# A change to a kernel

A Trainium2 kernel in raw Bass. Each change is traced through the code before it is run; then its result is given, and at the end why.

## The inputs

From the reference program:

~~~python
D_MODEL = 1024
BATCH = 1
SEQ = 512
DEPTH = 1
DEC_BATCH = 8
DEC_SEQ = 1
PAST_LEN = 1024
PAGE_SIZE = 128
N_META = 16
N_HEADS = 8
HEAD_DIM = 64
ATTN_WIDTH = N_HEADS * HEAD_DIM
N_IDX_HEADS = 8
IDX_DIM = 64
TOPK_MAX = 256
N_BUCKETS = 32
MAX_DISTANCE = 128
POOL_WINDOWS = (2, 4, 8, 16)
POOL_GROUPS = 4
POOL_WIDTH = D_MODEL // 2
POOL_GROUP_DIM = POOL_WIDTH // POOL_GROUPS
POOL_STATE = 15
N_EXPERTS = 32
TOP_EXPERTS = 4
D_EXPERT = D_MODEL
SWIGLU_LIMIT = 7.0
SWIGLU_ALPHA = 1.702
MOE_BLOCK = 64
Q_BLOCK = 128
EPS = 1e-6
SEG_WIDTHS = (ATTN_WIDTH, ATTN_WIDTH, ATTN_WIDTH, N_IDX_HEADS * IDX_DIM, IDX_DIM, N_IDX_HEADS, POOL_WIDTH, D_MODEL, D_MODEL)
IN_WIDTH = sum(SEG_WIDTHS)
kernel_name = 'dsa_pool_moe_hybrid_step'
_drawn_inputs = setup_inputs
def setup_inputs(seed: int = 0) -> dict:
    key = jax.random.key(seed)
    ks = jax.random.split(key, 24)
    f32 = jnp.float32
    n_pages = PAST_LEN // PAGE_SIZE
    n_used = DEC_BATCH * n_pages
    n_pool = n_used + n_used // 4
    def nrm(k, shape, scale):
        return jax.random.normal(k, shape, f32) * scale
    return {
        'x_prompt': nrm(ks[0], (BATCH, SEQ, D_MODEL), 1.0),
        'x_sample': nrm(ks[1], (DEC_BATCH, DEC_SEQ, D_MODEL), 1.0),
        'cache_k': nrm(ks[2], (DEPTH, n_pool, PAGE_SIZE, N_HEADS, HEAD_DIM), 1.0),
        'cache_v': nrm(ks[3], (DEPTH, n_pool, PAGE_SIZE, N_HEADS, HEAD_DIM), 1.0),
        'cache_kidx': nrm(ks[4], (DEPTH, n_pool, PAGE_SIZE, IDX_DIM), 1.0),
        'state_pool': nrm(ks[5], (DEPTH, DEC_BATCH, POOL_STATE, POOL_WIDTH), 1.0),
        'page_table': jax.random.permutation(ks[6], n_pool)[:n_used].reshape(DEC_BATCH, n_pages).astype(jnp.int32),
        'meta_tokens': nrm(ks[7], (N_META, D_MODEL), 1.0),
        'rel_bias': nrm(ks[8], (N_BUCKETS, N_HEADS), 0.5),
        'g_mix': 1.0 + nrm(ks[9], (DEPTH, D_MODEL), 0.05),
        'w_in': nrm(ks[10], (DEPTH, D_MODEL, IN_WIDTH), D_MODEL ** -0.5),
        'w_pool_mix': nrm(ks[11], (DEPTH, POOL_GROUPS, POOL_GROUP_DIM, POOL_GROUP_DIM), POOL_GROUP_DIM ** -0.5),
        'pool_scale': 1.0 + nrm(ks[12], (DEPTH, POOL_WIDTH), 0.05),
        'w_br_attn': nrm(ks[13], (DEPTH, ATTN_WIDTH, D_MODEL), ATTN_WIDTH ** -0.5),
        'w_br_pool': nrm(ks[14], (DEPTH, POOL_WIDTH, D_MODEL), POOL_WIDTH ** -0.5),
        'w_out': nrm(ks[15], (DEPTH, D_MODEL, D_MODEL), D_MODEL ** -0.5),
        'g_ffn': 1.0 + nrm(ks[16], (DEPTH, D_MODEL), 0.05),
        'w_router': nrm(ks[17], (DEPTH, D_MODEL, N_EXPERTS), D_MODEL ** -0.5),
        'b_router': nrm(ks[18], (DEPTH, N_EXPERTS), 0.01),
        'w_gate_up': nrm(ks[19], (DEPTH, N_EXPERTS, D_MODEL, 2 * D_EXPERT), D_MODEL ** -0.5),
        'b_gate_up': nrm(ks[20], (DEPTH, N_EXPERTS, 2 * D_EXPERT), 0.01),
        'w_down': nrm(ks[21], (DEPTH, N_EXPERTS, D_EXPERT, D_MODEL), D_EXPERT ** -0.5),
        'b_down': nrm(ks[22], (DEPTH, N_EXPERTS, D_MODEL), 0.01),
        'g_final': 1.0 + nrm(ks[23], (D_MODEL,), 0.05),
    }
def setup_inputs(seed=0):
    import zlib
    import numpy as np
    out = dict(_drawn_inputs(seed))
    spreads = {}
    factors = {'b_gate_up': 8.0, 'b_down': 8.0}
    for name, (base, spread) in spreads.items():
        noise = np.random.default_rng([zlib.crc32(name.encode()), seed]).standard_normal(out[name].shape)
        drawn = base * np.exp(spread * noise) if base else spread * noise
        out[name] = jnp.asarray(drawn.astype(out[name].dtype))
    for name, factor in factors.items():
        out[name] = (out[name] * factor).astype(out[name].dtype)
    return out
~~~

## The kernel

This version passes the check below. Parts that the changes do not touch are left out, as marked.

~~~python
from contextlib import ExitStack
import concourse.bass as bass
import numpy as np
from concourse import mybir
F32 = mybir.dt.float32
BF16 = mybir.dt.bfloat16
I32 = mybir.dt.int32
U32 = mybir.dt.uint32
ALU = mybir.AluOpType
ACT = mybir.ActivationFunctionType
AX = mybir.AxisListType
POOL = mybir.EngineType.Pool
SP = mybir.EngineType.SP
P = 128
D = 1024
KD = D // P
META, SEQ, NS = 16, 512, 8
NP_ = META + SEQ
NT = NP_ + NS
HALF = NT // 2
NQ = NT - META
HQ = NQ // 2
NTILE = 5
# ... lines 24 to 34 left out
NE, TOPE = 32, 4
CAP = 96
SLOTS = 128
GRP = 32
PASSES = -(-NQ // CAP)
SELS = NE + 1
ROUNDS = 3
SEG = 512
# ... lines 43 to 48 left out
RING = 4096
KEYS = [META + P * (t + 1) for t in range(QT)]
TROWS = [P, P, P, P, NS]
# ... lines 52 to 55 left out
def build_step(nc, xT, xnat, consts, g_mix, w_mt, w_v, w_mix, pool_scale, w_bra, w_brp, w_out,
# ... lines 57 to 60 left out
    with ctx:
        def sb(name, shape, dt=F32):
            return ctx.enter_context(nc.sbuf_tensor(name, shape, dt))
# ... lines 64 to 67 left out
        y_acc = dram("y_acc", (NQ + CAP, D))
        h_rows = dram("h_rows", (NQ + CAP, D))
        wi_row = dram("wi_row", (NS, H))
        W6 = sb("weight_ring", [P, 6 * RING])
        X1 = sb("region_x1", [P, KD * NT])
        X2 = sb("region_x2", [P, KD * NT])
        KI = sb("region_ki", [P, NT])
        WR = sb("region_w", [P, 4 * 1024])
# ... lines 76 to 83 left out
        mq = sb("mq", [2, 32])[:, :]
        mq4 = sb("mq4", [2, P])[:, :]
        dnew = sb("dnew", [32, 2, 32])[:, :, :]
        bias_new = sb("bias_new", [P, 1])[:, :]
        idx_i = [sb(f"idx_i{n}", [P, 1], I32) for n in range(2)]
        cnt_i = sb("cnt_i", [1, 8], I32)
        pt_sb = sb("pt_sb", [1, NS * NPAGE], I32)
        choices = sb("choices", [P, NTILE * SELS * 3])
        with ExitStack() as early:
            HR, QK, QI, VN = [early.enter_context(nc.sbuf_tensor(name, [P, n], F32)) for name, n in
# ... lines 94 to 99 stand in the diff
            n = int(np.prod(shape))
            v = region[:, at:at + n]
            names = "abcd"[:len(shape)]
            if len(shape) == 1:
                return v
            return v.rearrange(f"p ({' '.join(names)}) -> p {' '.join(names)}", **dict(zip(names[1:], shape[1:])))
        def slot(n):
            return n * RING
        ident = cst[:, C_ID:C_ID + P]
        tri = cst[:, C_TRI:C_TRI + P]
        iota96 = cst[:, C_IOTA:C_IOTA + CAP]
        iota_e = cst[:, C_EXP:C_EXP + NE]
# ... lines 112 to 169 left out
        gfin = part(WR, D, D)
# ... lines 171 to 174 left out
        rt_g = part(WR, 3648, NTILE, NE)
        rt_e = part(WR, 3808, NTILE, 8)
        rt_w = part(WR, 3848, NTILE, TOPE)
        rt_br = part(WR, 3872, NE)
        rt_cnt = part(WR, 3904, NE)
# ... lines 180 to 187 stand in the diff
        b_rows = part(XR, 2176 + 8 * SEG, ROUNDS * SEG)
        b_wide = part(XR, 2176 + 11 * SEG, ROUNDS, SEG)
        hTe = part(XR, 1280, KD, CAP)
        iota_b = part(XR, 2048, SLOTS)
        gate_t = [part(XR, 2176 + 4 * SEG * n, SEG) for n in range(2)]
# ... lines 193 to 200 stand in the diff
        psc_sb = small(8, 4)
        wi_nat = small(12, 40).rearrange("p (t h) -> p t h", h=H)
        wcol = small(52)
# ... lines 204 to 209 left out
        rms2 = small(194, 5)
        eps_t = small(200)
        sum4 = small(201, 5)
        gcol = [small(206 + n) for n in range(2)]
        spare = small(208)
        unused = [small(209 + n) for n in range(2)]
        top_v = part(WR, 3936, NTILE, 8)
        top_i = part(WR, 3976, NTILE, 8).bitcast(U32)
        PS = ctx.enter_context(nc.psum_tensor("PS", [P, 8, 512], F32))
        PSF = PS[:, :, :].rearrange("p a b -> p (a b)")
        def bank(n, w=512, at=0):
            return PSF[:, 512 * n + at:512 * n + at + w]
        PB = [PS[:, 0:2, :], PS[:, 2:4, :]]
        GB = [PS[:, 2 * n:2 * n + 2, :] for n in range(4)]
        AB = [PSF[:, 4 * 512:6 * 512], PSF[:, 6 * 512:8 * 512]]
        SB_ = [PSF[:, 0:1024], PSF[:, 6 * 512:8 * 512]]
        PTB = [bank(2), bank(3)]
        RX = bank(1)
        SS = PS[:, 4:6, :]
        PTR = [PSF[32 * n:32 * n + META, 5 * 512:5 * 512 + P] for n in range(2)]
        L_g = [bank(4, 256), bank(5, 256)]
        L_n = [bank(6, 1)[0:32], bank(7, 1)[0:32]]
        O_g = [bank(5), bank(6)]
        AO = [bank(4), bank(5)]
# ... lines 234 to 247 stand in the diff
        kv_full = [sem(f"kv_full{n}") for n in range(2)]
        r_full = [sem(f"ring_full{n}") for n in range(6)]
        gath = [sem(f"gathered{n}") for n in range(2)]
        x_full = [sem(f"x_full{n}") for n in range(4)]
        yf_full = [sem(f"yf_full{n}") for n in range(NTILE)]
        scat = [sem(f"scattered{n}") for n in range(2)]
# ... lines 254 to 275 left out
        def _(sp):
# ... lines 277 to 360 left out
            for t in range(NTILE):
                sp.dma_start(xn(t)[0:TROWS[t]], xnat[t * P:t * P + TROWS[t]]).then_inc(S["xn_in"], 16)
# ... lines 363 to 366 left out
            sp.dma_start(gfin, g_final.partition_broadcast(P)).then_inc(S["late_in"], 16)
            sp.dma_start(rt_br, b_router.partition_broadcast(P)).then_inc(S["late_in"], 16)
            for n, t in enumerate(WO_ORDER):
                sp.wait_ge(S["dve_taken"], KD + n + 1)
                sp.dma_start(y_acc[t * P:t * P + TROWS[t]], xn(t)[0:TROWS[t]]).then_inc(S["acc_init"], 16)
                sp.wait_ge(S["hf_done"], n + 1)
                sp.dma_start(h_rows[t * P:t * P + TROWS[t]], hf(t)[0:TROWS[t]]).then_inc(S["acc_init"], 16)
            for c in range(2):
# ... lines 375 to 381 stand in the diff
                with sp.Fori(first, NE) as e:
                    sp.wait_ge(S["round_done"], (b * NE + e - 1) * ROUNDS + 1)
                    ring_load(0, e)
                    sp.wait_ge(S["round_done"], (b * NE + e - 1) * ROUNDS + 2)
                    ring_load(2, e)
                    sp.wait_ge(S["round_done"], (b * NE + e - 1) * ROUNDS + 3)
                    ring_load(1, e)
                    ring_load(3, e)
                    sp.wait_ge(S["b_wide_done"], b * NE + e)
                    bias_load(e)
                    for c in range(2):
                        sp.wait_ge(S["down_done"], (b * NE + e - 1) * 2 + c + 1)
                        ring_load(4 + c, e)
# ... lines 395 to 409 stand in the diff
            n = [0]
            po.memset(ones[:, :], 1.0).then_inc(S["ones_set"], 1)
            po.memset(eps_t, EPS).then_inc(S["eps_set"], 1)
# ... lines 413 to 489 left out
            for i, (t, h) in enumerate(HEADS):
# ... lines 491 to 495 left out
                back = 512 - META - P * t
# ... lines 497 to 500 left out
            link(po, po.memset(zrow[0:CAP], 0.0), "po_step", n)
            for a in range(2):
                po.dma_start(y_acc[NQ:NQ + CAP, 512 * a:512 * a + 512], zrow[0:CAP]).then_inc(scat[a], 16)
                po.wait_ge(scat[a], 16)
                po.dma_start(h_rows[NQ:NQ + CAP, 512 * a:512 * a + 512], zrow[0:CAP]).then_inc(S["zero_rows"], 16)
            po.wait_ge(S["zero_rows"], 32)
            po.wait_ge(S["acc_init"], 16 * 2 * NTILE)
            def gather(b, e, u):
                po.wait_ge(S["idx_ready"], b * SELS + e + 1)
                po.sem_inc(S["pool_may"], 1)
# ... lines 511 to 537 stand in the diff
        def _(act):
            def take(j, dst, src, func=ACT.Copy, scale=1.0):
                act.wait_ge(S["proj_done"], j + 1)
                return nc.scalar.activation(dst, src, func, scale=scale)
# ... lines 542 to 547 left out
            for k in range(KD):
                if k % 2 == 0:
                    act.wait_ge(x_full[k // 2], 16)
                act.activation(sq[:, k, :], x_in[:, k, :], ACT.Square).then_inc(S["sq_done"], 1)
# ... lines 552 to 612 left out
            def pt_out(i):
# ... lines 614 to 619 left out
                rest, out = (PTR[i % 2], pt_r[i % 4]) if t == 3 else (PTB[i % 2][:, full:full + P], pt[i % 4][:, full:full + P])
# ... lines 621 to 625 left out
            for i, (t, h) in enumerate(HEADS):
                w = KEYS[t]
                act.wait_ge(S["lgp_done"], i + 1)
                act.activation(lg[i % 4][:, 0:w], lg[i % 4][:, 0:w], ACT.Exp, bias=nmax[:, i:i + 1], scale=-1.0,
                               accum_out=esum[:, i:i + 1]).then_inc(S["exp_done"], 1)
# ... lines 631 to 644 left out
            for n, t in enumerate(WO_ORDER):
# ... lines 646 to 650 left out
                act.activation(hf(t)[0:r], xn(t)[0:r], ACT.Square, accum_out=rms[0:r, t:t + 1]).then_inc(S["row_ms"], 1)
                act.wait_ge(S["row_ms"], 2 * n + 1)
                act.activation(rms[0:r, t:t + 1], rms[0:r, t:t + 1], ACT.Sqrt, bias=eps_t[0:r], scale=1.0 / D).then_inc(S["row_ms"], 1)
# ... lines 654 to 657 left out
            act.activation(rt_w, rt_w, ACT.Exp).then_inc(S["sel_ready"], 1)
            def hTe_out(n):
# ... lines 660 to 698 stand in the diff
        def _(pe):
            used = [0]
# ... lines 701 to 1010 left out
            def pick(n, e, u):
                pe.wait_ge(S["cmp_ready"], n)
                for t in range(NTILE):
                    mm = pe.matmul(bank(6, 6, 400 + 8 * u), cmpm[u][:, t, :], gx[:, t, bass.ds(e, 1), :].rearrange("p a x -> p (a x)"),
                                   start=(t == 0), stop=(t == NTILE - 1))
                mm.then_inc(S["slot_ready"], 1)
            def pick_rows_first():
                pe.wait_ge(S["cmp_ready"], 1)
# ... lines 1019 to 1024 stand in the diff
                for t in range(NTILE):
                    mm = pe.matmul(bank(RANK, 3, 200), cmpm[0][:, t, :], gx[:, t, 0, 3:6], start=(t == 0), stop=(t == NTILE - 1))
                mm.then_inc(S["gate_picked"], 1)
            def turn_rows(n, half, u):
                pe.wait_ge(gath[u], half * 16)
                for k in range(KD):
                    mm = pe.transpose(bank(5 + k // 4, CAP, CAP * (k % 4)), xg[u][0:CAP, P * k:P * k + P], ident[0:CAP, 0:CAP])
                mm.then_inc(S["xt_ready"], 1)
            def weights(c):
                return W6[:, slot(c):slot(c + 1)].rearrange("p (k x) -> p k x", k=KD)
            w_dn = W6[:, slot(4):slot(6)].rearrange("p (k x) -> p k x", k=KD)
            def gu_round(out, units, ks=range(KD)):
                for k in ks:
                    for j, (c, g) in enumerate(units):
                        mm = pe.matmul(out[GRP * j:GRP * j + GRP], hTe[:, k, GRP * g:GRP * g + GRP], weights(c)[:, k, :], start=(k == 0), stop=(k == KD - 1))
                if k == KD - 1:
                    mm.then_inc(S["round_done"], 1)
            def down_wide(ks):
                for k in ks:
                    for j, (q, g) in enumerate(((0, 0), (0, 1), (0, 2), (1, 2))):
                        pe.matmul(bank(3)[GRP * j:GRP * j + GRP], actT[:, k, GRP * g:GRP * g + GRP], w_dn[:, k, 512 * q:512 * q + 512],
                                  start=(k == 0), stop=(k == KD - 1))
            def down_rest(ks):
                for k in ks:
                    for j, (q, g) in enumerate(((2, 0), (2, 1), (3, 0), (3, 1))):
# ... lines 1050 to 1119 stand in the diff
            n = [0]
            L = lambda ins: link(dve, ins, "dve_step", n)
            dve.wait_ge(S["gmix_in"], 16)
            for k in range(KD):
                if k % 2 == 0:
                    dve.wait_ge(x_full[k // 2], 16)
                dve.tensor_scalar(xw[:, k, :], x_in[:, k, :], gmix_sb[:, k:k + 1], None, ALU.mult).then_inc(S["xg_done"], 1)
                if k % 2:
                    dve.wait_ge(S["sq_done"], k + 1)
                    if k == 1:
                        dve.tensor_tensor(ss, sq[:, 0, :], sq[:, 1, :], ALU.add).then_inc(S["sq_sum"], 1)
# ... lines 1131 to 1253 left out
            def find(n):
# ... lines 1255 to 1265 left out
                if t == 4:
                    L(ins)
                    ins = dve.tensor_tensor(rt_m[:, 4, :], rt_m[:, 4, :], valid.broadcast_to([P, NE]), ALU.mult)
# ... lines 1269 to 1310 left out
            def gates():
# ... lines 1312 to 1319 left out
                dve.tensor_reduce(rt_g, rt_eg.rearrange("p t k e -> p t e k"), AX.X, ALU.add).then_inc(S["g_ready"], 1)
                dve.wait_ge(S["g_ready"], 1)
                L(dve.tensor_copy(gx[:, :, 0:NE, 3], rt_g))
                L(dve.tensor_tensor(rt_eg[:, :, 1, :], rt_g, gx[:, :, 0:NE, 3], ALU.subtract))
                L(dve.tensor_copy(gx[:, :, 0:NE, 4], rt_eg[:, :, 1, :]))
                dve.tensor_tensor(gx[:, :, 0:NE, 5], rt_eg[:, :, 1, :], gx[:, :, 0:NE, 4], ALU.subtract).then_inc(S["gx_ready"], 1)
                dve.wait_ge(S["acc_init"], 16 * 2 * NTILE)
                dve.memset(b_rows, 0.0).then_inc(S["zero_late"], 1)
                dve.memset(act_t[1][64:P], 0.0).then_inc(S["zero_late"], 1)
                dve.wait_ge(S["gate_picked"], 1)
# ... lines 1330 to 1339 stand in the diff
                    .then_inc(S["unused_done"], 1)
                if gate:
                    dve.tensor_reduce(gcol[u], sl[:, 3:6], AX.X, ALU.add).then_inc(S["gcol_set"], 1)
                dve.wait_ge(S["unused_done"], 2 * nsel - 1)
# ... lines 1344 to 1424 stand in the diff
            fin_row(NTILE - 1)
def constants():
# ... lines 1427 to 1430 left out
    c[:, C_IOTA:C_IOTA + CAP] = np.arange(CAP)
# ... lines 1432 to 1516 left out
~~~

## The check

Each version is built for the chip and then run in the instruction-level simulator with its race detector on. The run must end, and the outputs must be finite and agree with the reference within bounds. A version can fail by a data race, a semaphore race, a deadlock, NaN or inf, wrong values, a read of memory that it has not written, or a refusal by the build. The simulator fills memory that was never written with NaN and refuses most reads of bytes that still belong to an earlier tile.

## Change 1, to the kernel above

~~~diff
--- before.py
+++ after.py
@@ -94,6 +94,10 @@
                               (("region_h", KD * NT), ("region_qk", 8 * NT), ("region_qi", 4 * NT), ("region_v", NTILE * AW))]
         XR = sb("region_experts", [P, 2176 + 14 * SEG])
         actT = sb("act_turned", [P, KD, CAP])
+        iota_row = sb("iota_row", [P, P])[:, :]
+        idx_f = sb("idx_f", [P, 1])[:, :]
+        warm = sb("warm", [P, 1])[:, :]
+        idx_t = sb("idx_t", [P, NTILE])[:, :]
         def rows_of(t):
             return slice(META + P * t, META + P * t + TROWS[t])
         def part(region, at, *shape):
@@ -180,8 +184,8 @@
         rt_before = part(X1, 3 * D, NTILE + 1, NE)
         posv = part(X1, 4 * D, NTILE, SELS)
         gx = choices[:, :].bitcast(BF16).rearrange("p (t e x) -> p t e x", t=NTILE, e=SELS)
-        gT = part(X2, 700, NTILE, P)
-        bd_sb = part(X2, 1340, D)
+        back = part(X2, 700, NTILE, P)
+        y_last = part(X2, 1340, D)
         xg = [part(X1, D * n, D) for n in range(2)]
         ysc = [part(X1, D * (2 + n), D) for n in range(2)]
         cmpm = [part(XR, NTILE * SLOTS // 2 * n, NTILE * SLOTS // 2).bitcast(BF16).rearrange("p (t s) -> p t s", t=NTILE) for n in range(2)]
@@ -193,8 +197,8 @@
         up_t = [part(XR, 2176 + 4 * SEG * n + SEG, SEG) for n in range(2)]
         sg_t = [part(XR, 2176 + 4 * SEG * n + 2 * SEG, SEG) for n in range(2)]
         act_t = [part(XR, 2176 + 4 * SEG * n + 3 * SEG, SEG) for n in range(2)]
-        yf = part(W6, 0, NTILE, D)
-        junk = part(W6, slot(2), D)
+        yf = [part(W6, D * t, D) if t < 4 else part(W6, slot(2), D) for t in range(NTILE)]
+        junk = part(W6, slot(2) + D, D)
         def small(at, n=1):
             return smalls[:, at:at + n]
         gmix_sb = small(0, 8)
@@ -234,14 +238,14 @@
         names = """Lqk_done acc_done acc_init actT_ready act_full act_taken all_added ao_scaled ao_taken
         as_ready attn_s_done b_mult b_rows_in b_wide_done bd_in bias_in biased causal_done clamp_done
         cmp_ready cnt_ready cst_in dots_ready down_done dve_step dve_taken eps_set exp_done exps_done fin_gb
-        fin_rs fin_sq fin_y gT_done gT_turned g_ready gate_picked gated gb_ready gcol_set gmix_in gx_ready
+        fin_rs fin_sq fin_y back_ready gT_done gT_turned g_ready gate_picked gated gb_ready gcol_set gmix_in gx_ready
         hTe_ready h_done hfT_ready hfT_taken hf_done idx_ready kidx_in kinew_set kvu late_in lgp_done lgs_done
         log_taken m_done m_ready mask_done mb_done mb_ready mq_done mxT_ready nmax_s og_ready om_done ones_set
         out_done po_step pool_done pool_may pool_pad proj_done psT_ready ps_norm pt_ready pt_taken ptz_done
         pv_pair rank_ready relu_done rms_set round_done router_ready row_ms rsumT_ready rsum_set s_ready
         sel_ready sidx_taken sig_done slot5_set slot_ready slots_moved small_in smask_done sq_done sq_sum
         ss_ready stT_in strip_in sums_ready turned unused_done up_full vnew_in vtail_out warm_set wblk_done
-        wcol_in wiT_in wi_out wo0_in wo1_in wv_in xg_done xn_in xt_ready y_ready zero_late zero_rows zi_set
+        wcol_in wiT_in wi_out wo0_in wo1_in wv_in xg_done xn_in xt_ready y_ready y_rest zero_late zero_rows zi_set
         zq_done zq_zero ztmp_in""".split()
         S = {n: sem(n) for n in names}
         w_full = [sem(f"w_full{n}") for n in range(4)]
@@ -375,7 +379,7 @@
                 ring_load(c, 0)
             sp.wait_ge(S["acc_init"], 16 * 2 * NTILE)
             sp.wait_ge(S["hfT_ready"], NTILE)
-            sp.dma_start(bd_sb[0:NE], b_down).then_inc(S["bd_in"], 16)
+            sp.dma_start(y_last[CAP:P], b_down).then_inc(S["bd_in"], 16)
             sp.wait_ge(S["zero_late"], 1)
             bias_load(0)
             def experts(b, first):
@@ -395,15 +399,17 @@
             experts(0, 1)
             sp.wait_ge(S["cnt_ready"], 1)
             most = sp.value_load(cnt_i[0:1, 0:1], min_val=0, max_val=NQ)
-            with sp.Fori(1, PASSES) as b:
-                with sp.If(b * CAP < most):
-                    experts(b, 0)
+            with sp.If(CAP < most):
+                with sp.Fori(1, PASSES) as b:
+                    with sp.If(b * CAP < most):
+                        experts(b, 0)
             sp.wait_ge(S["all_added"], 1)
+            sp.wait_ge(S["round_done"], (NE - 1) * ROUNDS + 2)
             for t in range(NTILE):
-                sp.dma_start(yf[0:TROWS[t], t, :], y_acc[t * P:t * P + TROWS[t]]).then_inc(yf_full[t], 16)
+                sp.dma_start(yf[t][0:TROWS[t]], y_acc[t * P:t * P + TROWS[t]]).then_inc(yf_full[t], 16)
             for t in range(NTILE):
                 sp.wait_ge(S["fin_y"], t + 1)
-                sp.dma_start(o_y[t * P:t * P + TROWS[t]], yf[0:TROWS[t], t, :]).then_inc(S["out_done"], 16)
+                sp.dma_start(o_y[t * P:t * P + TROWS[t]], yf[t][0:TROWS[t]]).then_inc(S["out_done"], 16)
             sp.wait_ge(S["out_done"], 16 * (4 + NTILE))
         @block.gpsimd
         def _(po):
@@ -511,27 +517,36 @@
                 po.indirect_dma_start(xg[u][0:CAP], None, h_rows, bass.IndirectOffsetOnAxis(ap=idx_i[u][0:CAP, :], axis=0),
                                       bounds_check=NQ - 1, oob_is_err=False)\
                     .then_inc(gath[u], 16)
-            def experts(b):
+            def pair(b, i, first=False, last=False):
+                for u in range(2):
+                    e = i * 2 + u
+                    gather(b, e + 1, 1 - u)
+                    if u == 0:
+                        po.wait_ge(scat[1], (b * (NE // 2) + i + (1 if first else 0)) * 16)
+                    else:
+                        po.wait_ge(scat[0], (b * (NE // 2) + i + 2) * 16)
+                    if last and u == 1:
+                        continue
+                    po.wait_ge(S["y_ready"], b * NE + e + 2)
+                    po.sem_inc(S["pool_may"], 1)
+                    po.indirect_dma_start(y_acc, bass.IndirectOffsetOnAxis(ap=idx_i[u][0:CAP, :], axis=0),
+                                          ysc[u][0:CAP], None, compute_op=ALU.add).then_inc(scat[u], 16)
+            def experts(b, first=False):
                 gather(b, 0, 0)
-                with po.Fori(0, NE // 2) as i:
-                    for u in range(2):
-                        e = i * 2 + u
-                        gather(b, e + 1, 1 - u)
-                        if u == 0:
-                            po.wait_ge(scat[1], (b * (NE // 2) + i + 1) * 16)
-                        else:
-                            po.wait_ge(scat[0], (b * (NE // 2) + i + 2) * 16)
-                        po.wait_ge(S["y_ready"], b * NE + e + 2)
-                        po.sem_inc(S["pool_may"], 1)
-                        po.indirect_dma_start(y_acc, bass.IndirectOffsetOnAxis(ap=idx_i[u][0:CAP, :], axis=0),
-                                              ysc[u][0:CAP], None, compute_op=ALU.add).then_inc(scat[u], 16)
-                po.wait_ge(scat[1], (b * (NE // 2) + NE // 2 + 1) * 16)
-            experts(0)
+                with po.Fori(0, NE // 2 - 1 if first else NE // 2) as i:
+                    pair(b, i, first)
+                if not first:
+                    po.wait_ge(scat[1], (b * (NE // 2) + NE // 2) * 16)
+            def last_pair():
+                pair(0, NE // 2 - 1, True, True)
+            experts(0, True)
             po.wait_ge(S["cnt_ready"], 1)
             most = po.value_load(cnt_i[0:1, 0:1], min_val=0, max_val=NQ)
-            with po.Fori(1, PASSES) as b:
-                with po.If(b * CAP < most):
-                    experts(b)
+            last_pair()
+            with po.If(CAP < most):
+                with po.Fori(1, PASSES) as b:
+                    with po.If(b * CAP < most):
+                        experts(b)
             po.wait_ge(S["cnt_ready"], 1)
             po.memset(spare, 0.0).then_inc(S["all_added"], 1)
         @block.scalar
@@ -660,39 +675,52 @@
                 act.wait_ge(S["xt_ready"], n)
                 act.activation(hTe.rearrange("p (a k) s -> p a (k s)", a=2), PS[:, 5:7, 0:4 * CAP], ACT.Copy).then_inc(S["hTe_ready"], 1)
             tA = bank(7).rearrange("p (k s) -> p k s", k=4)
-            def experts(b):
+            def pair(b, i, first=False, last=False):
+                for u in range(2):
+                    e = i * 2 + u
+                    ne = b * NE + e
+                    act.wait_ge(S["clamp_done"], ne * 2 + 1)
+                    act.activation(sg_t[0], gate_t[0], ACT.Sigmoid, scale=1.702).then_inc(S["sig_done"], 1)
+                    act.wait_ge(S["turned"], ne * 2 + 1)
+                    act.activation(actT[:, 0:4, :], tA[:, :, 0:CAP], ACT.Copy)
+                    act.activation(actT[:, 4:8, 64:CAP], tA[:, :, CAP:SLOTS], ACT.Copy).then_inc(S["actT_ready"], 1)
+                    act.wait_ge(S["clamp_done"], ne * 2 + 2)
+                    act.activation(sg_t[1][0:64], gate_t[1][0:64], ACT.Sigmoid, scale=1.702).then_inc(S["sig_done"], 1)
+                    if last and u == 1:
+                        act.activation(warm, eps_t, ACT.Sqrt)
+                    act.wait_ge(S["turned"], ne * 2 + 2)
+                    act.activation(actT[:, 4:8, 0:64], tA[:, :, 0:64], ACT.Copy).then_inc(S["actT_ready"], 1)
+                    hTe_out(b * SELS + e + 2)
+                    if last and u == 1:
+                        act.wait_ge(S["down_done"], ne * 2 + 2)
+                        act.activation(y_last[0:CAP, 0:512], bank(3)[0:CAP], ACT.Copy)
+                        act.activation(y_last[0:64, 768:D], bank(4, 256)[64:SLOTS], ACT.Copy).then_inc(S["y_ready"], 1)
+                        continue
+                    act.wait_ge(scat[u], (b * (NE // 2) + i + (1 if u == 0 or first else 0)) * 16)
+                    act.wait_ge(S["down_done"], ne * 2 + 2)
+                    act.activation(ysc[u][0:CAP, 0:512], bank(3)[0:CAP], ACT.Copy)
+                    act.activation(ysc[u][64:CAP, 512:D], bank(3)[CAP:SLOTS], ACT.Copy)
+                    act.activation(ysc[u][0:64, 512:768], bank(4, 256)[0:64], ACT.Copy)
+                    act.activation(ysc[u][0:64, 768:D], bank(4, 256)[64:SLOTS], ACT.Copy).then_inc(S["y_ready"], 1)
+            def experts(b, first=False):
                 hTe_out(b * SELS + 1)
-                with act.Fori(0, NE // 2) as i:
-                    for u in range(2):
-                        e = i * 2 + u
-                        ne = b * NE + e
-                        act.wait_ge(S["clamp_done"], ne * 2 + 1)
-                        act.activation(sg_t[0], gate_t[0], ACT.Sigmoid, scale=1.702).then_inc(S["sig_done"], 1)
-                        act.wait_ge(S["turned"], ne * 2 + 1)
-                        act.activation(actT[:, 0:4, :], tA[:, :, 0:CAP], ACT.Copy)
-                        act.activation(actT[:, 4:8, 64:CAP], tA[:, :, CAP:SLOTS], ACT.Copy).then_inc(S["actT_ready"], 1)
-                        act.wait_ge(S["clamp_done"], ne * 2 + 2)
-                        act.activation(sg_t[1][0:64], gate_t[1][0:64], ACT.Sigmoid, scale=1.702).then_inc(S["sig_done"], 1)
-                        act.wait_ge(S["turned"], ne * 2 + 2)
-                        act.activation(actT[:, 4:8, 0:64], tA[:, :, 0:64], ACT.Copy).then_inc(S["actT_ready"], 1)
-                        hTe_out(b * SELS + e + 2)
-                        act.wait_ge(scat[u], (b * (NE // 2) + i + 1) * 16)
-                        act.wait_ge(S["down_done"], ne * 2 + 2)
-                        act.activation(ysc[u][0:CAP, 0:512], bank(3)[0:CAP], ACT.Copy)
-                        act.activation(ysc[u][64:CAP, 512:D], bank(3)[CAP:SLOTS], ACT.Copy)
-                        act.activation(ysc[u][0:64, 512:768], bank(4, 256)[0:64], ACT.Copy)
-                        act.activation(ysc[u][0:64, 768:D], bank(4, 256)[64:SLOTS], ACT.Copy).then_inc(S["y_ready"], 1)
+                with act.Fori(0, NE // 2 - 1 if first else NE // 2) as i:
+                    pair(b, i, first)
+            def last_pair():
+                pair(0, NE // 2 - 1, True, True)
             act.sem_inc(S["y_ready"], 1)
-            experts(0)
+            experts(0, True)
             act.wait_ge(S["cnt_ready"], 1)
             most = act.value_load(cnt_i[0:1, 0:1], min_val=0, max_val=NQ)
-            with act.Fori(1, PASSES) as b:
-                with act.If(b * CAP < most):
-                    experts(b)
+            last_pair()
+            with act.If(CAP < most):
+                with act.Fori(1, PASSES) as b:
+                    with act.If(b * CAP < most):
+                        experts(b)
             for t in range(NTILE):
                 r = TROWS[t]
                 act.wait_ge(S["fin_gb"], t + 1)
-                act.activation(junk[0:r], yf[0:r, t, :], ACT.Square, accum_out=rms2[0:r, t:t + 1]).then_inc(S["fin_sq"], 1)
+                act.activation(junk[0:r], yf[t][0:r], ACT.Square, accum_out=rms2[0:r, t:t + 1]).then_inc(S["fin_sq"], 1)
                 act.wait_ge(S["fin_sq"], t + 1)
                 act.activation(rms2[0:r, t:t + 1], rms2[0:r, t:t + 1], ACT.Sqrt, bias=eps_t[0:r], scale=1.0 / D).then_inc(S["fin_rs"], 1)
         @block.tensor
@@ -1019,6 +1047,11 @@
                 for t in range(NTILE):
                     mm = pe.matmul(bank(6, 3, 400), cmpm[0][:, t, :], gx[:, t, 0, 0:3], start=(t == 0), stop=(t == NTILE - 1))
                 mm.then_inc(S["slot_ready"], 1)
+            def turn_gates():
+                pe.wait_ge(S["g_ready"], 1)
+                for t in range(4):
+                    pe.matmul(bank(2, P, P * t)[CAP:P], rt_g[:, t, :], ident, start=True, stop=True)
+                pe.matmul(bank(7, P)[CAP:P], rt_g[:, 4, :], ident, start=True, stop=True).then_inc(S["gT_turned"], 1)
             def pick_gates_first():
                 pe.wait_ge(S["gx_ready"], 1)
                 pe.matmul(bank(RANK, NE, NE * NTILE), ones[:, :], rt_before[:, NTILE, :], start=True, stop=True)
@@ -1050,70 +1083,76 @@
                         mm = pe.matmul(bank(4, 256)[GRP * j:GRP * j + GRP], actT[:, k, GRP * g:GRP * g + GRP], w_dn[:, k, 256 * q:256 * q + 256],
                                        start=(k == 0), stop=(k == KD - 1))
                 mm.then_inc(S["down_done"], 1)
+            def pair(b, i, first=False, last=False):
+                for u in range(2):
+                    e = i * 2 + u
+                    ne = b * NE + e
+                    pe.wait_ge(r_full[0], (ne + 1) * 16)
+                    pe.wait_ge(r_full[1], (ne + 1) * 16)
+                    pe.wait_ge(S["hTe_ready"], b * SELS + e + 1)
+                    gu_round(bank(0), ((0, 0), (0, 1), (0, 2), (1, 2)))
+                    pick(b * SELS + e + 2, e + 1, 1 - u)
+                    pe.wait_ge(r_full[2], (ne + 1) * 16)
+                    pe.wait_ge(r_full[3], (ne + 1) * 16)
+                    gu_round(bank(1), ((2, 0), (2, 1), (2, 2), (3, 2)))
+                    rest = ((1, 0), (1, 1), (3, 0), (3, 1))
+                    gu_round(bank(2), rest, range(6))
+                    pe.wait_ge(S["act_full"], ne * 2 + 1)
+                    for k in range(4):
+                        mm = pe.transpose(bank(7, P, P * k), act_t[0][:, P * k:P * k + P], ident)
+                    mm.then_inc(S["turned"], 1)
+                    gu_round(bank(2), rest, range(6, KD))
+                    pe.wait_ge(S["actT_ready"], ne * 2 + 1)
+                    pe.wait_ge(S["y_ready"], ne + 1)
+                    pe.wait_ge(r_full[4], (ne + 1) * 16)
+                    down_wide(range(4))
+                    down_rest(range(4))
+                    pe.wait_ge(S["act_full"], ne * 2 + 2)
+                    for k in range(4):
+                        mm = pe.transpose(bank(7, P, P * k), act_t[1][:, P * k:P * k + P], ident)
+                    mm.then_inc(S["turned"], 1)
+                    if u == 0:
+                        turn_rows(b * SELS + e + 2, b * (NE // 2) + i + 1, 1)
+                    else:
+                        turn_rows(b * SELS + e + 2, b * (NE // 2 + 1) + i + 2, 0)
+                    pe.wait_ge(S["actT_ready"], ne * 2 + 2)
+                    pe.wait_ge(r_full[5], (ne + 1) * 16)
+                    down_wide(range(4, KD))
+                    down_rest(range(4, KD))
             def experts(b, first=False):
                 if first:
                     pick_rows_first()
+                    turn_gates()
                 else:
                     pick(b * SELS + 1, 0, 0)
                 turn_rows(b * SELS + 1, b * (NE // 2 + 1) + 1, 0)
                 if first:
                     pick_gates_first()
                     pe.wait_ge(S["zero_late"], 2)
-                with pe.Fori(0, NE // 2) as i:
-                    for u in range(2):
-                        e = i * 2 + u
-                        ne = b * NE + e
-                        pe.wait_ge(r_full[0], (ne + 1) * 16)
-                        pe.wait_ge(r_full[1], (ne + 1) * 16)
-                        pe.wait_ge(S["hTe_ready"], b * SELS + e + 1)
-                        gu_round(bank(0), ((0, 0), (0, 1), (0, 2), (1, 2)))
-                        pick(b * SELS + e + 2, e + 1, 1 - u)
-                        pe.wait_ge(r_full[2], (ne + 1) * 16)
-                        pe.wait_ge(r_full[3], (ne + 1) * 16)
-                        gu_round(bank(1), ((2, 0), (2, 1), (2, 2), (3, 2)))
-                        rest = ((1, 0), (1, 1), (3, 0), (3, 1))
-                        gu_round(bank(2), rest, range(6))
-                        pe.wait_ge(S["act_full"], ne * 2 + 1)
-                        for k in range(4):
-                            mm = pe.transpose(bank(7, P, P * k), act_t[0][:, P * k:P * k + P], ident)
-                        mm.then_inc(S["turned"], 1)
-                        gu_round(bank(2), rest, range(6, KD))
-                        pe.wait_ge(S["actT_ready"], ne * 2 + 1)
-                        pe.wait_ge(S["y_ready"], ne + 1)
-                        pe.wait_ge(r_full[4], (ne + 1) * 16)
-                        down_wide(range(4))
-                        down_rest(range(4))
-                        pe.wait_ge(S["act_full"], ne * 2 + 2)
-                        for k in range(4):
-                            mm = pe.transpose(bank(7, P, P * k), act_t[1][:, P * k:P * k + P], ident)
-                        mm.then_inc(S["turned"], 1)
-                        if u == 0:
-                            turn_rows(b * SELS + e + 2, b * (NE // 2) + i + 1, 1)
-                        else:
-                            turn_rows(b * SELS + e + 2, b * (NE // 2 + 1) + i + 2, 0)
-                        pe.wait_ge(S["actT_ready"], ne * 2 + 2)
-                        pe.wait_ge(r_full[5], (ne + 1) * 16)
-                        down_wide(range(4, KD))
-                        down_rest(range(4, KD))
+                with pe.Fori(0, NE // 2 - 1 if first else NE // 2) as i:
+                    pair(b, i, first)
+            def last_pair():
+                pair(0, NE // 2 - 1, True, True)
             experts(0, True)
             pe.wait_ge(S["cnt_ready"], 1)
             most = pe.value_load(cnt_i[0:1, 0:1], min_val=0, max_val=NQ)
-            with pe.Fori(1, PASSES) as b:
-                with pe.If(b * CAP < most):
-                    experts(b)
-            pe.wait_ge(S["g_ready"], 1)
-            for t in range(4):
-                pe.transpose(bank(2, P, P * t)[0:NE], rt_g[:, t, :], ident)
-            pe.transpose(bank(7, P)[0:NE], rt_g[:, 4, :], ident).then_inc(S["gT_turned"], 1)
+            last_pair()
+            with pe.If(CAP < most):
+                pe.wait_ge(S["y_rest"], 1)
+                with pe.Fori(1, PASSES) as b:
+                    with pe.If(b * CAP < most):
+                        experts(b)
+                pe.wait_ge(S["all_added"], 1)
             pe.wait_ge(S["bd_in"], 16)
             pe.wait_ge(S["gT_done"], 1)
+            pe.wait_ge(S["back_ready"], 1)
+            pe.wait_ge(S["y_ready"], NE + 1)
+            pe.wait_ge(S["y_rest"], 1)
             for t in range(NTILE):
-                if t == 1:
-                    pe.wait_ge(S["all_added"], 1)
                 if t == 4:
                     pe.wait_ge(S["fin_gb"], 1)
                 for a in range(2):
-                    mm = pe.matmul(GB[t % 4][0:TROWS[t], a, :], gT[0:NE, t, 0:TROWS[t]], bd_sb[0:NE, 512 * a:512 * a + 512], start=True, stop=True)
+                    mm = pe.matmul(GB[t % 4][0:TROWS[t], a, :], back[:, t, 0:TROWS[t]], y_last[:, 512 * a:512 * a + 512], start=True, stop=True)
                 mm.then_inc(S["gb_ready"], 1)
         @block.vector
         def _(dve):
@@ -1330,10 +1369,20 @@
                 dve.tensor_reduce(gcol[0], bank(RANK, 3, 200), AX.X, ALU.add).then_inc(S["gcol_set"], 1)
                 L(dve.tensor_reduce(rt_cnt[0:1, 0:1], bank(RANK, NE, NE * NTILE)[0:1], AX.X, ALU.max))
                 dve.tensor_copy(cnt_i[0:1, 0:1], rt_cnt[0:1, 0:1]).then_inc(S["cnt_ready"], 1)
+                dve.wait_ge(S["gT_turned"], 1)
+                dve.tensor_copy(back[CAP:P, 0:4, :], bank(2)[CAP:P].rearrange("p (t x) -> p t x", t=4))
+                dve.tensor_copy(back[CAP:P, 4, :], bank(7, P)[CAP:P]).then_inc(S["gT_done"], 1)
+                dve.tensor_copy(iota_row[:, 0:CAP], iota96)
+                L(dve.tensor_scalar(iota_row[:, CAP:P], iota96[:, 0:P - CAP], float(CAP), None, ALU.add))
+            def last_rows():
+                L(dve.scalar_tensor_tensor(out=idx_t[0:CAP], in0=iota_e[0:CAP, 0:NTILE], scalar=-float(P),
+                                           in1=idx_f[0:CAP].broadcast_to([CAP, NTILE]), op0=ALU.mult, op1=ALU.add))
+                dve.tensor_tensor(back[0:CAP], iota_row[0:CAP].unsqueeze(1).broadcast_to([CAP, NTILE, P]),
+                                  idx_t[0:CAP].unsqueeze(2).broadcast_to([CAP, NTILE, P]), ALU.is_equal).then_inc(S["back_ready"], 1)
             def compare(e, u):
                 dve.tensor_tensor(cmpm[u], iota_b.unsqueeze(1).broadcast_to([P, NTILE, SLOTS]),
                                   posv[:, :, bass.ds(e, 1)].broadcast_to([P, NTILE, SLOTS]), ALU.is_equal).then_inc(S["cmp_ready"], 1)
-            def slot_rows(nsel, u, gate=False):
+            def slot_rows(nsel, u, gate=False, floats=False):
                 dve.wait_ge(S["slot_ready"], nsel)
                 sl = bank(6, 6, 400 + 8 * u)
                 dve.scalar_tensor_tensor(out=unused[u][0:CAP], in0=trash[0:CAP], scalar=sl[0:CAP, 2:3], in1=trash[0:CAP], op0=ALU.mult, op1=ALU.subtract)\
@@ -1344,81 +1393,91 @@
                 dve.scalar_tensor_tensor(out=unused[u][0:CAP], in0=sl[0:CAP, 1:2], scalar=-float(P), in1=unused[u][0:CAP], op0=ALU.mult, op1=ALU.add)\
                     .then_inc(S["unused_done"], 1)
                 dve.wait_ge(S["unused_done"], 2 * nsel)
+                if floats:
+                    L(dve.tensor_tensor(idx_f[0:CAP], sl[0:CAP, 0:1], unused[u][0:CAP], ALU.subtract))
                 dve.tensor_tensor(idx_i[u][0:CAP, :], sl[0:CAP, 0:1], unused[u][0:CAP], ALU.subtract).then_inc(S["idx_ready"], 1)
-            def index(nsel, u):
-                slot_rows(nsel, u, gate=True)
+            def index(nsel, u, floats=False):
+                slot_rows(nsel, u, gate=True, floats=floats)
+            def pair(b, i, first=False, last=False):
+                for u in range(2):
+                    e = i * 2 + u
+                    ne = b * NE + e
+                    dve.wait_ge(S["b_rows_in"], (ne + 1) * 16)
+                    compare(e + 1, 1 - u)
+                    dve.stream_shuffle(b_wide.rearrange("p r x -> p (r x)"), b_rows, [0] * GRP).then_inc(S["b_wide_done"], 1)
+                    dve.wait_ge(S["b_wide_done"], ne + 1)
+                    dve.wait_ge(S["round_done"], ne * ROUNDS + 1)
+                    dve.tensor_tensor(gate_t[0], bank(0), b_wide[:, 0, :], ALU.add).then_inc(S["biased"], 1)
+                    dve.wait_ge(S["biased"], ne * 4 + 1)
+                    dve.tensor_scalar(gate_t[0], gate_t[0], 7.0, None, ALU.min).then_inc(S["clamp_done"], 1)
+                    if u == 0:
+                        dve.wait_ge(scat[1], (b * (NE // 2) + i + (1 if first else 0)) * 16)
+                    else:
+                        dve.wait_ge(scat[0], (b * (NE // 2) + i + 2) * 16)
+                    index(b * SELS + e + 2, 1 - u, floats=last and u == 0)
+                    dve.wait_ge(S["gcol_set"], b * SELS + e + 1)
+                    dve.wait_ge(S["sig_done"], ne * 2 + 1)
+                    dve.scalar_tensor_tensor(out=gate_t[0], in0=gate_t[0], scalar=gcol[u], in1=sg_t[0], op0=ALU.mult, op1=ALU.mult)\
+                        .then_inc(S["gated"], 1)
+                    dve.wait_ge(S["round_done"], ne * ROUNDS + 2)
+                    dve.tensor_tensor(up_t[0], bank(1), b_wide[:, 1, :], ALU.add).then_inc(S["biased"], 1)
+                    dve.wait_ge(S["biased"], ne * 4 + 2)
+                    dve.tensor_scalar(up_t[0], up_t[0], 7.0, -7.0, ALU.min, ALU.max).then_inc(S["up_full"], 1)
+                    dve.wait_ge(S["gated"], ne * 2 + 1)
+                    dve.wait_ge(S["up_full"], ne * 2 + 1)
+                    dve.scalar_tensor_tensor(out=act_t[0], in0=up_t[0], scalar=1.0, in1=gate_t[0], op0=ALU.add, op1=ALU.mult)\
+                        .then_inc(S["act_full"], 1)
+                    dve.wait_ge(S["round_done"], ne * ROUNDS + 3)
+                    dve.tensor_tensor(gate_t[1][0:64], bank(2)[0:64], b_wide[0:64, 2, :], ALU.add).then_inc(S["biased"], 1)
+                    dve.wait_ge(S["biased"], ne * 4 + 3)
+                    dve.tensor_scalar(gate_t[1][0:64], gate_t[1][0:64], 7.0, None, ALU.min).then_inc(S["clamp_done"], 1)
+                    dve.tensor_tensor(up_t[1][0:64], bank(2)[64:P], b_wide[64:P, 2, :], ALU.add).then_inc(S["biased"], 1)
+                    dve.wait_ge(S["biased"], ne * 4 + 4)
+                    dve.tensor_scalar(up_t[1][0:64], up_t[1][0:64], 7.0, -7.0, ALU.min, ALU.max).then_inc(S["up_full"], 1)
+                    dve.wait_ge(S["sig_done"], ne * 2 + 2)
+                    dve.scalar_tensor_tensor(out=gate_t[1][0:64], in0=gate_t[1][0:64], scalar=gcol[u][0:64], in1=sg_t[1][0:64],
+                                             op0=ALU.mult, op1=ALU.mult).then_inc(S["gated"], 1)
+                    dve.wait_ge(S["gated"], ne * 2 + 2)
+                    dve.wait_ge(S["up_full"], ne * 2 + 2)
+                    dve.scalar_tensor_tensor(out=act_t[1][0:64], in0=up_t[1][0:64], scalar=1.0, in1=gate_t[1][0:64],
+                                             op0=ALU.add, op1=ALU.mult).then_inc(S["act_full"], 1)
+                    if last and u == 0:
+                        last_rows()
+                    if last and u == 1:
+                        dve.wait_ge(S["down_done"], ne * 2 + 2)
+                        dve.tensor_copy(y_last[64:CAP, 512:D], bank(3)[CAP:SLOTS])
+                        dve.tensor_copy(y_last[0:64, 512:768], bank(4, 256)[0:64]).then_inc(S["y_rest"], 1)
             def experts(b, first=False):
                 compare(0, 0)
                 if first:
                     gates()
                 else:
                     index(b * SELS + 1, 0)
-                with dve.Fori(0, NE // 2) as i:
-                    for u in range(2):
-                        e = i * 2 + u
-                        ne = b * NE + e
-                        dve.wait_ge(S["b_rows_in"], (ne + 1) * 16)
-                        compare(e + 1, 1 - u)
-                        dve.stream_shuffle(b_wide.rearrange("p r x -> p (r x)"), b_rows, [0] * GRP).then_inc(S["b_wide_done"], 1)
-                        dve.wait_ge(S["b_wide_done"], ne + 1)
-                        dve.wait_ge(S["round_done"], ne * ROUNDS + 1)
-                        dve.tensor_tensor(gate_t[0], bank(0), b_wide[:, 0, :], ALU.add).then_inc(S["biased"], 1)
-                        dve.wait_ge(S["biased"], ne * 4 + 1)
-                        dve.tensor_scalar(gate_t[0], gate_t[0], 7.0, None, ALU.min).then_inc(S["clamp_done"], 1)
-                        if u == 0:
-                            dve.wait_ge(scat[1], (b * (NE // 2) + i + 1) * 16)
-                        else:
-                            dve.wait_ge(scat[0], (b * (NE // 2) + i + 2) * 16)
-                        index(b * SELS + e + 2, 1 - u)
-                        dve.wait_ge(S["gcol_set"], b * SELS + e + 1)
-                        dve.wait_ge(S["sig_done"], ne * 2 + 1)
-                        dve.scalar_tensor_tensor(out=gate_t[0], in0=gate_t[0], scalar=gcol[u], in1=sg_t[0], op0=ALU.mult, op1=ALU.mult)\
-                            .then_inc(S["gated"], 1)
-                        dve.wait_ge(S["round_done"], ne * ROUNDS + 2)
-                        dve.tensor_tensor(up_t[0], bank(1), b_wide[:, 1, :], ALU.add).then_inc(S["biased"], 1)
-                        dve.wait_ge(S["biased"], ne * 4 + 2)
-                        dve.tensor_scalar(up_t[0], up_t[0], 7.0, -7.0, ALU.min, ALU.max).then_inc(S["up_full"], 1)
-                        dve.wait_ge(S["gated"], ne * 2 + 1)
-                        dve.wait_ge(S["up_full"], ne * 2 + 1)
-                        dve.scalar_tensor_tensor(out=act_t[0], in0=up_t[0], scalar=1.0, in1=gate_t[0], op0=ALU.add, op1=ALU.mult)\
-                            .then_inc(S["act_full"], 1)
-                        dve.wait_ge(S["round_done"], ne * ROUNDS + 3)
-                        dve.tensor_tensor(gate_t[1][0:64], bank(2)[0:64], b_wide[0:64, 2, :], ALU.add).then_inc(S["biased"], 1)
-                        dve.wait_ge(S["biased"], ne * 4 + 3)
-                        dve.tensor_scalar(gate_t[1][0:64], gate_t[1][0:64], 7.0, None, ALU.min).then_inc(S["clamp_done"], 1)
-                        dve.tensor_tensor(up_t[1][0:64], bank(2)[64:P], b_wide[64:P, 2, :], ALU.add).then_inc(S["biased"], 1)
-                        dve.wait_ge(S["biased"], ne * 4 + 4)
-                        dve.tensor_scalar(up_t[1][0:64], up_t[1][0:64], 7.0, -7.0, ALU.min, ALU.max).then_inc(S["up_full"], 1)
-                        dve.wait_ge(S["sig_done"], ne * 2 + 2)
-                        dve.scalar_tensor_tensor(out=gate_t[1][0:64], in0=gate_t[1][0:64], scalar=gcol[u][0:64], in1=sg_t[1][0:64],
-                                                 op0=ALU.mult, op1=ALU.mult).then_inc(S["gated"], 1)
-                        dve.wait_ge(S["gated"], ne * 2 + 2)
-                        dve.wait_ge(S["up_full"], ne * 2 + 2)
-                        dve.scalar_tensor_tensor(out=act_t[1][0:64], in0=up_t[1][0:64], scalar=1.0, in1=gate_t[1][0:64],
-                                                 op0=ALU.add, op1=ALU.mult).then_inc(S["act_full"], 1)
+                with dve.Fori(0, NE // 2 - 1 if first else NE // 2) as i:
+                    pair(b, i, first)
+            def last_pair():
+                pair(0, NE // 2 - 1, True, True)
             experts(0, True)
             dve.wait_ge(S["cnt_ready"], 1)
             most = dve.value_load(cnt_i[0:1, 0:1], min_val=0, max_val=NQ)
-            with dve.Fori(1, PASSES) as b:
-                with dve.If(b * CAP < most):
-                    dve.tensor_scalar(iota_b, iota_b, float(CAP), None, ALU.add).then_inc(S["slots_moved"], 1)
-                    dve.wait_ge(S["slots_moved"], b)
-                    experts(b)
+            last_pair()
+            with dve.If(CAP < most):
+                with dve.Fori(1, PASSES) as b:
+                    with dve.If(b * CAP < most):
+                        dve.tensor_scalar(iota_b, iota_b, float(CAP), None, ALU.add).then_inc(S["slots_moved"], 1)
+                        dve.wait_ge(S["slots_moved"], b)
+                        experts(b)
             def fin_row(t):
                 r = TROWS[t]
                 dve.wait_ge(S["fin_rs"], t + 1)
                 L(dve.reciprocal(rms2[0:r, t:t + 1], rms2[0:r, t:t + 1]))
-                dve.scalar_tensor_tensor(out=yf[0:r, t, :], in0=yf[0:r, t, :], scalar=rms2[0:r, t:t + 1], in1=gfin[0:r],
+                dve.scalar_tensor_tensor(out=yf[t][0:r], in0=yf[t][0:r], scalar=rms2[0:r, t:t + 1], in1=gfin[0:r],
                                          op0=ALU.mult, op1=ALU.mult).then_inc(S["fin_y"], 1)
-            dve.wait_ge(S["gT_turned"], 1)
-            dve.wait_ge(S["bd_in"], 16)
-            L(dve.tensor_copy(gT[0:NE, 0:4, :], bank(2)[0:NE].rearrange("p (t x) -> p t x", t=4)))
-            dve.tensor_copy(gT[0:NE, 4, :], bank(7, P)[0:NE]).then_inc(S["gT_done"], 1)
             for t in range(NTILE):
                 r = TROWS[t]
                 dve.wait_ge(yf_full[t], 16)
                 dve.wait_ge(S["gb_ready"], t + 1)
-                y2 = yf[0:r, t, :].rearrange("p (a b) -> p a b", a=2)
+                y2 = yf[t][0:r].rearrange("p (a b) -> p a b", a=2)
                 dve.tensor_tensor(y2, GB[t % 4][0:r], y2, ALU.add).then_inc(S["fin_gb"], 1)
                 if t:
                     fin_row(t - 1)
~~~

### Trace

1. Hunks in order.
- New SBUF tensors: `iota_row`, `idx_f`, `warm`, `idx_t`.
- X2: `gT` becomes `back` at 700..1340 and `bd_sb` becomes `y_last` at 1340..2364.
- `yf` becomes a list in ring slots 0 and 2; `junk` moves to slot(2)+1024.
- Semaphores `back_ready` and `y_rest` are new.
- SP: `b_down` goes to partitions 96..127, an outer `If` is added, and `round_done` is waited before the `yf` loads.
- Pool, ACT, PE and DVE: the first pass loops 15 pairs, then `last_pair()`. Expert 31 is not scattered.
- PE: `turn_gates` runs early in banks 2 and 7, and the final matmul contracts 128 rows.
- DVE: early `back` copies, `last_rows`, an `idx_f` write, and two copies into `y_last`.

2. Space. The additions are 128+1+1+5 words, 540 B. They come after the `early` stack, whose four regions take 4288+4288+2144+2560 = 13280 words. `XR` and `actT` take 9344+768 = 10112, so the additions end well inside the freed 13280 words. They land on the old `region_qi`. `iota_row` is written after `gate_picked`, once the router is done. Space closes.

3. Pool `scat` counts. The zeroing of `y_acc` gives each `scat` 16. In the first pass at i=0, u=0 needs `scat[1]` 16 (present) and u=1 needs `scat[0]` 32, one scatter later. At i=7 the needs are 128 and 144, both met. In the last pair u=0 needs `scat[1]` 256 = 1+15 units, and u=1 needs `scat[0]` 272 = 1+16 units. Both are reachable, and they also prove every scatter landed before `all_added`.

4. Does the missing scatter break later passes? At b=1, i=0, `scat[1]` is 256 and the wait is (16+0)*16 = 256. The end of b=1 asks for 512 and holds 256+256. ACT with u=1 asks for (16b+i)*16, the same count. `scat[0]` keeps its extra unit. The counts are exact, so no buffer is reused early.

5. Gather side. `turn_rows(33, 17, 0)` needs `gath[0]` 272; gathers into 0 are one plus 16. `idx_i[1]` for expert 31 feeds only gather 32, whose completion PE waits before the next selection. No index tile is overwritten in flight.

6. `turn_gates` order. PE waits `g_ready` after `pick_rows_first`. DVE raises it before it waits `gate_picked` or `gT_turned`. Nothing printed before `g_ready` needs a later PE step, so no cycle appears. Lines 1312 to 1319 are left out.

7. Banks 2 and 7 at partitions 96..127. Could PE overwrite them before DVE copies? The next bank 2 writer is the third round of expert 0, after `pick(2, ...)`, which waits `cmp_ready` 2. That comes from `compare(1, 1)`, issued on DVE after both copies, and the Trainium skill describes VectorE as strict FIFO. Bank 7 waits additionally for `act_full`. The four bank 2 matmuls use disjoint columns, each a complete group, so clearing written bits loses nothing.

8. A matmul by `ident` mixes rows, where a transpose did not: could a NaN in the unused rows of `rt_g[:, 4, :]` spread? Those rows already enter `gx[:, t, 0, 3:6]` and are contracted over all 128 partitions in `pick_gates_first`, and `rt_m` tile 4 is multiplied by `valid`. A NaN there would have spoiled the previous gates too. The shape [32,128] at partition 96 is a whole column quadrant.

9. `back` early in X2. The copy follows `acc_init`, waited in `gates()`, and the router. Old X2 users are in lines left out; the printed `bd_sb` load at the neighbouring range needed only `acc_init` and `hfT_ready`, which the copy also follows.

10. Indices. `index(32, 1, floats=True)` at e=30 is selection e=31. The value is sl0 + 128*sl1 + trash*(1-sl2). `last_rows` subtracts 128*t, provided `iota_e` holds 0..31; its filling line is left out. For used slots token 300 gives t=2, column 44. The trash rows of `y_acc` start at 520; with that base they give columns from 8 in tile 4, and only 0:8 is read. For t=3, 520-384 = 136 exceeds 127. `L` separates `idx_f`, `idx_t` and `back`. `iota_row` has 0..95 and 96..127.

11. `y_last` coverage. ACT writes rows 0..95, columns 0..511, and rows 0..63, 768..1023. DVE writes rows 64..95, 512..1023, and rows 0..63, 512..767. DMA writes rows 96..127. Every byte is written once. The source quadrants match the old four copies.

12. ACT and DVE now read bank 3 together: a collision? ACT reads partitions 0..95, DVE 96..127. In bank 4 ACT reads 64..127, DVE 0..63. The Trainium skill's PSUM page measured different quadrants of one bank as clean and collisions per bank × quadrant. Each engine's pair is disjoint in quadrants, whatever their timing.

13. Final matmul. PE waits `bd_in`, `gT_done`, `back_ready`, `y_ready` 33 and `y_rest` 1. `y_ready` is 1 plus 32 increments by ACT, so 33 means the last copy. Banks 5 and 7 were read by ACT before that, and bank 6 by DVE before `y_rest`. With t=4, GB[0] waits `fin_gb` 1. In the extra-pass branch PE also waits `all_added`, which follows the last scatter. `y_rest` guards bank 3 before b=1.

14. `yf` in the ring. `all_added` can now precede expert 31's later matmuls. SP adds `round_done` 31*3+2 = 95. Slot 0 is read in round 1 and slot 2 in round 2; round 3 reads slots 1 and 3. `yf` occupies slot 0 exactly (4096 words) and 1024 words of slot 2; `junk` follows and is written after `fin_gb`. Later passes finish through `all_added`.

15. Legality and values. `CAP < most` reflects to a greater-than on the loaded value, and `bass.ds(32, 1)` fits SELS=33. Unused slots have a zero gate, so their products are zero as long as the rows in `xg` are finite. `warm` has one writer and `eps_t` is set.

16. Weighing. No count or order printed fails. The riskiest access is the `yf` load over live weights, closed by `sp.wait_ge(S["round_done"], (NE - 1) * ROUNDS + 2)`; next is the shared read of bank 3, closed by quadrants. Residual doubt lies in left-out X2 users and constants. The forecast is a pass.

Verdict before the run: it passes the check (chance of passing: 82 in 100).

### Result

The version passed the check. It also gave the right result on a Trainium2 chip.

## Why change 1 passed

A near version failed with a data race:

~~~text
PsumBankConflict: PSUM bank conflict (core 0): PE WRITE(PS) and the earlier DVE READ(PS) both use PSUM bank 6, partitions 0-31, and nothing orders them: the earlier instruction is DVE instruction #1023 and engine PE is only synchronized with DVE instructions through #1022.
Prior Instruction I-8861 : DVE TensorTensor out=[dt.float32@idx_f_set:[[1, 96], [1, 1]]] in=[dt.float32@PS_set+3480:[[4096, 96], [1, 1]], dt.float32@smalls_set+210:[[212, 96], [1, 1]]] op=AluOpType.subtract  update:S[dve_step]++1
[cut]
~~~

From that version to this one:

~~~diff
--- before.py
+++ after.py
@@ -1375,6 +1375,5 @@
                 dve.tensor_copy(iota_row[:, 0:CAP], iota96)
                 L(dve.tensor_scalar(iota_row[:, CAP:P], iota96[:, 0:P - CAP], float(CAP), None, ALU.add))
-            def last_rows(u):
-                L(dve.tensor_tensor(idx_f[0:CAP], bank(6, 1, 400 + 8 * u)[0:CAP], unused[u][0:CAP], ALU.subtract))
+            def last_rows():
                 L(dve.scalar_tensor_tensor(out=idx_t[0:CAP], in0=iota_e[0:CAP, 0:NTILE], scalar=-float(P),
                                            in1=idx_f[0:CAP].broadcast_to([CAP, NTILE]), op0=ALU.mult, op1=ALU.add))
@@ -1384,5 +1383,5 @@
                 dve.tensor_tensor(cmpm[u], iota_b.unsqueeze(1).broadcast_to([P, NTILE, SLOTS]),
                                   posv[:, :, bass.ds(e, 1)].broadcast_to([P, NTILE, SLOTS]), ALU.is_equal).then_inc(S["cmp_ready"], 1)
-            def slot_rows(nsel, u, gate=False):
+            def slot_rows(nsel, u, gate=False, floats=False):
                 dve.wait_ge(S["slot_ready"], nsel)
                 sl = bank(6, 6, 400 + 8 * u)
@@ -1395,7 +1394,9 @@
                     .then_inc(S["unused_done"], 1)
                 dve.wait_ge(S["unused_done"], 2 * nsel)
+                if floats:
+                    L(dve.tensor_tensor(idx_f[0:CAP], sl[0:CAP, 0:1], unused[u][0:CAP], ALU.subtract))
                 dve.tensor_tensor(idx_i[u][0:CAP, :], sl[0:CAP, 0:1], unused[u][0:CAP], ALU.subtract).then_inc(S["idx_ready"], 1)
-            def index(nsel, u):
-                slot_rows(nsel, u, gate=True)
+            def index(nsel, u, floats=False):
+                slot_rows(nsel, u, gate=True, floats=floats)
             def pair(b, i, first=False, last=False):
                 for u in range(2):
@@ -1414,5 +1415,5 @@
                     else:
                         dve.wait_ge(scat[0], (b * (NE // 2) + i + 2) * 16)
-                    index(b * SELS + e + 2, 1 - u)
+                    index(b * SELS + e + 2, 1 - u, floats=last and u == 0)
                     dve.wait_ge(S["gcol_set"], b * SELS + e + 1)
                     dve.wait_ge(S["sig_done"], ne * 2 + 1)
@@ -1442,5 +1443,5 @@
                                              op0=ALU.add, op1=ALU.mult).then_inc(S["act_full"], 1)
                     if last and u == 0:
-                        last_rows(1)
+                        last_rows()
                     if last and u == 1:
                         dve.wait_ge(S["down_done"], ne * 2 + 2)
~~~

The easiest place to break was the new read of the slot sums in PSUM bank 6. `last_rows` needs expert 31's token indices as floats, and those come from `sl[0:CAP, 0:1]`. PE next writes bank 6 in `turn_rows`, whose transposes for k = 4 to 7 go to `bank(5 + k // 4, ...)`.

Here `L(dve.tensor_tensor(idx_f[0:CAP], ...))` stands in `slot_rows` before the subtract that raises `idx_ready`. Pool gathers after `idx_ready`, and PE waits `gath[u]` before `turn_rows`. The read is made during expert 30's iteration, and the last `act_full` increment of expert 30, which PE also waits for before these transposes, comes later still in DVE order. `last_rows` then reads only SBUF.

The near version read `bank(6, 1, 400 + 8 * u)` inside `last_rows(1)`, directly after the `act_full` increment. The message's input offset 3480 is 6*512 + 408, exactly that operand. PE was ordered with DVE only through #1022, likely the `act_full` instruction, and the read was #1023. The PE writer is not named; likely it is `turn_rows`. Its columns 0 to 383 of bank 6 miss column 408.

The deciding rule, in the message and on the Trainium skill's PSUM page, goes by bank and 32-partition quadrant, not by address. That page calls such an overlap a hardware error.

The trace in hindsight. Steps 3, 4, 13 and 14 carry most of the pass: the counts 256, 272, 33 and 95 recount correctly. Step 12 correctly separates the bank 3 and bank 4 readers by quadrant. The nearest real risk was missed: step 10 checks the values of `idx_f` and says `L` separates the DVE operations, but never orders its bank 6 read against PE's transposes. Step 5 follows the gather chain that closes it, only for index tiles.

Step 8 cites only expert 0's gate column; `pick` contracts the others. Steps 6, 9 and 10 rest partly on left-out lines, and step 7 also on the unprinted bank of `RANK`. The pass settles those doubts for this run; the extra passes may be not run.

To carry over. When a late computation takes a value from a shared PSUM bank, find that bank's next PE write and check that the DVE read comes before the increment PE waits for; disjoint columns in the same quadrant do not help.
